# Forward DFT of the depthwise convolution on windows 0 to 3: F32R high/low operands, mask-multiply windows, and re-homed buffers

A Trainium2 kernel in Tile, reviewed for correctness before it was run.

## The reference

~~~python
import jax, jax.numpy as jnp
from jax import lax
import numpy as np
D_MODEL = 1024
BATCH = 1
SEQ = 256
DEPTH = 2
GRID_W = 64
CTX_LEN = 256
N_MIXERS = 2
D_FF = 4 * D_MODEL
CONV_WIDTH = 31
CONV_DIM = D_MODEL
MLSTM_INNER = 2 * D_MODEL
MLSTM_HEADS = 4
MLSTM_HEAD_DIM = MLSTM_INNER // MLSTM_HEADS
QKV_CONV_WIDTH = 5
CHUNK = 128
N_A = (DEPTH + 1) // 2
N_B = DEPTH // 2
ALPHA = (2 * DEPTH) ** 0.25
BETA = (8 * DEPTH) ** -0.25
LN_EPS = 1e-5
kernel_name = 'hybrid_conformer_mlstm_dit_block'
def layer_norm(x, g, b):
    xf = x.astype(jnp.float32)
    mu = jnp.mean(xf, axis=-1, keepdims=True)
    var = jnp.mean(jnp.square(xf - mu), axis=-1, keepdims=True)
    return ((xf - mu) * lax.rsqrt(var + LN_EPS) * g.astype(jnp.float32) + b.astype(jnp.float32)).astype(x.dtype)
def adaln(cvec, w, b):
    return jnp.split(jax.nn.silu(cvec) @ w + b, 6, axis=-1)
def modulate(x, shift, scale):
    return x * (1 + scale) + shift
def dwconv(x, w):
    return lax.conv_general_dilated(x, w[:, None, :], window_strides=(1,), padding='SAME',
                                    dimension_numbers=('NWC', 'WIO', 'NWC'),
                                    feature_group_count=x.shape[-1])
def sq_relu_mlp(u, w1, w2):
    return jnp.square(jax.nn.relu(u @ w1)) @ w2
def conformer_conv(u, rows, w_pw1, b_pw1, w_dw, b_dw, ln_g, ln_b, w_pw2, b_pw2):
    a = u @ w_pw1 + b_pw1
    a = a[..., :CONV_DIM] * jax.nn.sigmoid(a[..., CONV_DIM:])
    bsz, s, ch = a.shape
    if rows is None:
        a = dwconv(a, w_dw)
    else:
        a = dwconv(a.reshape(bsz * rows, GRID_W, ch), w_dw).reshape(bsz, s, ch)
    a = jax.nn.silu(layer_norm(a + b_dw, ln_g, ln_b))
    return a @ w_pw2 + b_pw2
def mlstm_chunk_scan(q, k, v, i_pre, f_pre, state):
    bsz, nh, s, dh = q.shape
    nc = s // CHUNK
    def to_chunks(t):
        return jnp.moveaxis(t.reshape(bsz, nh, nc, CHUNK, *t.shape[3:]), 2, 0)
    lf = jax.nn.log_sigmoid(f_pre)
    lower = jnp.tril(jnp.ones((CHUNK, CHUNK), dtype=bool))
    def step(carry, xs):
        C, n, m = carry
        qc, kc, vc, ic, lfc = xs
        bcum = jnp.cumsum(lfc, axis=-1)
        dlog = bcum[..., :, None] - bcum[..., None, :] + ic[..., None, :]
        dlog = jnp.where(lower, dlog, -jnp.inf)
        inter = bcum + m[..., None]
        m_row = jnp.maximum(inter, jnp.max(dlog, axis=-1))
        scores = jnp.einsum('bhtd,bhsd->bhts', qc, kc) * jnp.exp(dlog - m_row[..., None])
        w_inter = jnp.exp(inter - m_row)
        num = jnp.einsum('bhts,bhsd->bhtd', scores, vc) + w_inter[..., None] * jnp.einsum('bhtd,bhde->bhte', qc, C)
        den = jnp.sum(scores, axis=-1) + w_inter * jnp.einsum('bhtd,bhd->bht', qc, n)
        h = num / jnp.maximum(jnp.abs(den), jnp.exp(-m_row))[..., None]
        b_last = bcum[..., -1]
        dk = b_last[..., None] - bcum + ic
        m_new = jnp.maximum(b_last + m, jnp.max(dk, axis=-1))
        wk = jnp.exp(dk - m_new[..., None])[..., None] * kc
        decay = jnp.exp(b_last + m - m_new)
        C_new = decay[..., None, None] * C + jnp.einsum('bhsd,bhse->bhde', wk, vc)
        n_new = decay[..., None] * n + jnp.sum(wk, axis=2)
        return (C_new, n_new, m_new), h
    state, h = lax.scan(step, state, (to_chunks(q), to_chunks(k), to_chunks(v), to_chunks(i_pre), to_chunks(lf)))
    h = jnp.moveaxis(h, 0, 2).reshape(bsz, nh, s, dh)
    return h, state
def mlstm_features(u, w_up, w_conv, b_conv, w_q, w_k, w_v, w_gate, b_gate, w_o, b_o):
    up = u @ w_up
    xm, z = up[..., :MLSTM_INNER], up[..., MLSTM_INNER:]
    xc = jax.nn.silu(dwconv(xm, w_conv) + b_conv)
    q, k, v = xc @ w_q, xc @ w_k, xm @ w_v
    gates = jnp.concatenate([q, k, v], axis=-1) @ w_gate + b_gate
    o = jax.nn.sigmoid(xm @ w_o + b_o)
    return xc, z, q, k, v, gates, o
def to_heads(t):
    bsz, s, _ = t.shape
    return jnp.transpose(t.reshape(bsz, s, MLSTM_HEADS, MLSTM_HEAD_DIM), (0, 2, 1, 3)).astype(jnp.float32)
def bidir_scan(feats, states):
    _, _, q, k, v, gates, _ = feats
    qh = to_heads(q)
    kh = to_heads(k) * (MLSTM_HEAD_DIM ** -0.5)
    vh = to_heads(v)
    g = jnp.moveaxis(gates.astype(jnp.float32), -1, 1)
    i_f, f_f, i_b, f_b = jnp.split(g, 4, axis=1)
    h_f, st_f = mlstm_chunk_scan(qh, kh, vh, i_f, f_f, states[0])
    flip = lambda t: jnp.flip(t, axis=2)
    h_b, st_b = mlstm_chunk_scan(flip(qh), flip(kh), flip(vh), flip(i_b), flip(f_b), states[1])
    return h_f, flip(h_b), (st_f, st_b)
def mlstm_output(feats, h_f, h_b, gn_g, skip, w_down):
    xc, z, _, _, _, _, o = feats
    bsz, s, _ = o.shape
    from_heads = lambda t: jnp.transpose(t, (0, 2, 1, 3)).reshape(bsz, s, MLSTM_INNER)
    of = o.astype(jnp.float32)
    hsum = of[..., :MLSTM_INNER] * from_heads(h_f) + of[..., MLSTM_INNER:] * from_heads(h_b)
    hh = hsum.reshape(bsz, s, MLSTM_HEADS, MLSTM_HEAD_DIM)
    mu = jnp.mean(hh, axis=-1, keepdims=True)
    var = jnp.mean(jnp.square(hh - mu), axis=-1, keepdims=True)
    hn = ((hh - mu) * lax.rsqrt(var + LN_EPS)).reshape(bsz, s, MLSTM_INNER) * gn_g.astype(jnp.float32)
    y = (hn.astype(xc.dtype) + skip * xc) * jax.nn.silu(z)
    return y @ w_down
def mlstm_mixer(u, uc, need_ctx, w_up, w_conv, b_conv, w_q, w_k, w_v, w_gate, b_gate, w_o, b_o, gn_g, skip, w_down):
    p_in = (w_up, w_conv, b_conv, w_q, w_k, w_v, w_gate, b_gate, w_o, b_o)
    bsz = u.shape[0]
    zero_state = (jnp.zeros((bsz, MLSTM_HEADS, MLSTM_HEAD_DIM, MLSTM_HEAD_DIM), jnp.float32),
                  jnp.zeros((bsz, MLSTM_HEADS, MLSTM_HEAD_DIM), jnp.float32),
                  jnp.zeros((bsz, MLSTM_HEADS), jnp.float32))
    fc = mlstm_features(uc, *p_in)
    hf_c, hb_c, ctx_states = bidir_scan(fc, (zero_state, zero_state))
    fl = mlstm_features(u, *p_in)
    hf, hb, _ = bidir_scan(fl, ctx_states)
    y = mlstm_output(fl, hf, hb, gn_g, skip, w_down).astype(u.dtype)
    yc = mlstm_output(fc, hf_c, hb_c, gn_g, skip, w_down).astype(u.dtype) if need_ctx else None
    return y, yc
def setup_inputs(seed: int = 0) -> dict:
    key = jax.random.key(seed)
    ks = iter(jax.random.split(key, 48))
    def nrm(shape, scale):
        return jax.random.normal(next(ks), shape, jnp.float32) * scale
    D, E, H = D_MODEL, MLSTM_INNER, MLSTM_HEADS
    i_bias = nrm((N_B, 2, H), 0.1)
    f_bias = jnp.linspace(3.0, 6.0, H)[None, None, :] + nrm((N_B, 2, H), 0.1)
    b_gate = jnp.concatenate([i_bias[:, 0], f_bias[:, 0], i_bias[:, 1], f_bias[:, 1]], axis=-1)
    return {
        'x': nrm((BATCH, SEQ, D), 1.0),
        'c': nrm((BATCH, D), 1.0),
        'ctx': nrm((BATCH, CTX_LEN, D), 1.0),
        'c_ctx': nrm((D,), 1.0),
        'ada_w': nrm((DEPTH, D, 6 * D), 0.5 * D ** -0.5),
        'ada_b': nrm((DEPTH, 6 * D), 0.02),
        'ln1_g': 1.0 + nrm((DEPTH, D), 0.05),
        'ln1_b': nrm((DEPTH, D), 0.02),
        'ln2_g': 1.0 + nrm((DEPTH, D), 0.05),
        'ln2_b': nrm((DEPTH, D), 0.02),
        'mlp_w1': nrm((DEPTH, D, D_FF), D ** -0.5),
        'mlp_w2': nrm((DEPTH, D_FF, D), BETA * D_FF ** -0.5),
        'conv_w_pw1': nrm((N_A, D, 2 * CONV_DIM), D ** -0.5),
        'conv_b_pw1': nrm((N_A, 2 * CONV_DIM), 0.02),
        'conv_w_dw': nrm((N_A, CONV_WIDTH, CONV_DIM), CONV_WIDTH ** -0.5),
        'conv_b_dw': nrm((N_A, CONV_DIM), 0.02),
        'conv_ln_g': 1.0 + nrm((N_A, CONV_DIM), 0.05),
        'conv_ln_b': nrm((N_A, CONV_DIM), 0.02),
        'conv_w_pw2': nrm((N_A, CONV_DIM, D), BETA * CONV_DIM ** -0.5),
        'conv_b_pw2': nrm((N_A, D), 0.02),
        'ml_w_up': nrm((N_B, D, 2 * E), D ** -0.5),
        'ml_w_conv': nrm((N_B, QKV_CONV_WIDTH, E), QKV_CONV_WIDTH ** -0.5),
        'ml_b_conv': nrm((N_B, E), 0.02),
        'ml_w_q': nrm((N_B, E, E), E ** -0.5),
        'ml_w_k': nrm((N_B, E, E), E ** -0.5),
        'ml_w_v': nrm((N_B, E, E), E ** -0.5),
        'ml_w_gate': nrm((N_B, 3 * E, 4 * H), (3 * E) ** -0.5),
        'ml_b_gate': b_gate,
        'ml_w_o': nrm((N_B, E, 2 * E), E ** -0.5),
        'ml_b_o': nrm((N_B, 2 * E), 0.02),
        'ml_gn_g': 1.0 + nrm((N_B, E), 0.05),
        'ml_skip': 1.0 + nrm((N_B, E), 0.05),
        'ml_w_down': nrm((N_B, E, D), BETA * E ** -0.5),
    }
def reference(x, c, ctx, c_ctx, ada_w, ada_b, ln1_g, ln1_b, ln2_g, ln2_b, mlp_w1, mlp_w2,
              conv_w_pw1, conv_b_pw1, conv_w_dw, conv_b_dw, conv_ln_g, conv_ln_b, conv_w_pw2, conv_b_pw2,
              ml_w_up, ml_w_conv, ml_b_conv, ml_w_q, ml_w_k, ml_w_v, ml_w_gate, ml_b_gate, ml_w_o, ml_b_o,
              ml_gn_g, ml_skip, ml_w_down):
    rows = x.shape[1] // GRID_W
    h, hc = x, ctx
    for i in range(DEPTH):
        need_ctx = i < DEPTH - 1
        j = i // N_MIXERS
        sh1, sc1, g1, sh2, sc2, g2 = adaln(c[:, None, :], ada_w[i], ada_b[i])
        csh1, csc1, cg1, csh2, csc2, cg2 = adaln(c_ctx, ada_w[i], ada_b[i])
        u = modulate(h, sh1, sc1)
        uc = modulate(hc, csh1, csc1)
        if i % N_MIXERS == 0:
            cp = (conv_w_pw1[j], conv_b_pw1[j], conv_w_dw[j], conv_b_dw[j], conv_ln_g[j], conv_ln_b[j],
                  conv_w_pw2[j], conv_b_pw2[j])
            y = conformer_conv(u, rows, *cp)
            yc = conformer_conv(uc, None, *cp) if need_ctx else None
        else:
            y, yc = mlstm_mixer(u, uc, need_ctx, ml_w_up[j], ml_w_conv[j], ml_b_conv[j], ml_w_q[j], ml_w_k[j],
                                ml_w_v[j], ml_w_gate[j], ml_b_gate[j], ml_w_o[j], ml_b_o[j], ml_gn_g[j],
                                ml_skip[j], ml_w_down[j])
        h = layer_norm(ALPHA * h + g1 * y, ln1_g[i], ln1_b[i])
        h = layer_norm(ALPHA * h + g2 * sq_relu_mlp(modulate(h, sh2, sc2), mlp_w1[i], mlp_w2[i]), ln2_g[i], ln2_b[i])
        if need_ctx:
            hc = layer_norm(ALPHA * hc + cg1 * yc, ln1_g[i], ln1_b[i])
            hc = layer_norm(ALPHA * hc + cg2 * sq_relu_mlp(modulate(hc, csh2, csc2), mlp_w1[i], mlp_w2[i]),
                            ln2_g[i], ln2_b[i])
    return h
_drawn_inputs = setup_inputs
def setup_inputs(seed=0):
    import zlib
    import numpy as np
    out = dict(_drawn_inputs(seed))
    spreads = {}
    factors = {'ada_b': 3.146,
     'conv_b_pw1': 8.0,
     'conv_b_dw': 8.0,
     'conv_ln_g': 8.0,
     'conv_ln_b': 22.548,
     'conv_b_pw2': 8.0,
     'ml_b_conv': 8.0,
     'ml_b_o': 25.839,
     'ml_gn_g': 28.757,
     'ml_skip': 27.235}
    for name, (base, spread) in spreads.items():
        noise = np.random.default_rng([zlib.crc32(name.encode()), seed]).standard_normal(out[name].shape)
        drawn = base * np.exp(spread * noise) if base else spread * noise
        out[name] = __import__('jax').numpy.asarray(drawn.astype(out[name].dtype))
    for name, factor in factors.items():
        out[name] = (out[name] * factor).astype(out[name].dtype)
    return out
~~~

## The kernel before

This version passed the check below.

Parts that the change does not touch are left out, as marked.

~~~python
from contextlib import ExitStack, nullcontext
import concourse.bass as bass
import concourse.tile as tile
from concourse import mybir
from concourse.masks import make_identity, make_lower_triangular, make_upper_triangular
from concourse._compat import with_exitstack
F32 = mybir.dt.float32
F32R = mybir.dt.float32r
I32 = mybir.dt.int32
AF = mybir.ActivationFunctionType
ALU = mybir.AluOpType
P = 128
D = 1024
DT = D // P
E = 2048
ET = E // P
FF = 4096
T = 512
C = 256
H = 4
DH = E // H
NTAP = 31
L = 128
QTAP = 5
ALPHA = 4.0 ** 0.25
EPS = 1e-5
NEG = -1e30
NW = 4
# ... lines 29 to 41 left out
_VECS = [
# ... lines 43 to 49 left out
_OFF = {}
# ... lines 51 to 54 left out
NV = _n
SIN = [0.04908738521150206, -1.9713259752628328e-05, 2.375024666952367e-09, -1.362541721690793e-13,
       4.5547093986116045e-18, -9.525127885874304e-23]
MAGIC = 1.5 * 2.0 ** 23
@with_exitstack
def hybrid_kernel(ctx: ExitStack, tc: tile.TileContext, xT, vecs_d, taps_d, bdw_d, ada0_w, ada_w, adaT_w, adaU_w, wg_d, pw1a, pw1, pw2, w1_0, w2_0,
                  w1_1, w2_1, up_x, up_z, wv, wo, bo_d, wk, wq, wqT, wdown, rows_d, out):
    nc = tc.nc
    PSUM = bass.MemoryType.PSUM
    con = ctx.enter_context(tc.tile_pool(name="con", bufs=1))
    wp = ctx.enter_context(tc.tile_pool(name="wp", bufs=1))
    tp = ctx.enter_context(tc.tile_pool(name="tp", bufs=1))
    xp = ctx.enter_context(tc.tile_pool(name="xp", bufs=1))
    pp = ctx.enter_context(tc.tile_pool(name="pp", bufs=1, space=PSUM))
    dp = ctx.enter_context(tc.tile_pool(name="dp", bufs=1, space=bass.MemoryType.DRAM))
# ... lines 70 to 73 left out
    def tmp(tag, dt=F32):
        return tp.tile([P, T], dt, tag=tag, name=nm(tag), bufs={"E": 4, "S": 2, "L": 2, "F": 1}[tag])
    def maker(pool, tag, bufs):
        def make(dt=F32):
            return pool.tile([P, T], dt, tag=tag, name=nm(tag), bufs=bufs)
        return make
    X = maker(xp, "x", DT)
    def psum(tag="mm"):
        return pp.tile([P, 512], F32, tag=tag, name=nm(tag), bufs={"mm": 3, "ln": 2, "fl": 1, "cv": 2}[tag])
    phase = []
    def open_pool(name):
        cm = tc.tile_pool(name=name, bufs=1)
# ... lines 86 to 89 left out
    vecs = con.tile([P, NV], F32, name="vecs")
# ... lines 91 to 98 left out
    HL = L // 2
    exact = dict(channel_multiplier=0, allow_small_or_imprecise_dtypes=True)
    pc = con.tile([P, 8], F32, name="pc")
# ... lines 102 to 106 left out
    ident = con.tile([P, P], F32, name="ident")
    make_identity(nc, ident)
    ones_r = con.tile([P, P], F32R, name="ones")
    ones = ones_r.bitcast(F32)
    nc.vector.memset(ones, 1.0)
    inv_h = con.tile([P, P], F32, name="inv_h")
    nc.vector.memset(inv_h, 1.0 / DH)
    inv_c = con.tile([P, 1], F32, name="inv_c")
    nc.vector.memset(inv_c, 1.0 / D)
    eps = con.tile([P, 1], F32, name="eps")
    nc.vector.memset(eps, EPS)
    def raw_load(src):
        raw = wp.tile([P, 2048], F32, tag="raw", name=nm("raw"), bufs=3)
        loaded[0] = nc.sync.dma_start(raw[:, :src.shape[-1]], src).ins
        return raw
    loaded = [None]
    def split(hi, lo, src):
        c = nc.scalar.copy(hi, src)
        lastsub[0] = nc.vector.tensor_tensor(lo, src, hi.bitcast(F32), op=ALU.subtract).ins
# ... lines 126 to 128 left out
    def split_w(src, make=None):
# ... lines 130 to 137 left out
        hi = wp.tile([P, 1024], F32R, tag="wh", name=nm("wh"), bufs=NW)[:, :n]
        lo = wp.tile([P, 1024], F32R, tag="wl", name=nm("wl"), bufs=NW)[:, :n]
# ... lines 140 to 283 left out
    cs = con.tile([P, DT, 48], F32, name="cs")
    nc.vector.memset(cs, 0.0)
    ada = [con.tile([P, 48, 2], F32, name=f"ada{l}") for l in range(2)]
# ... lines 287 to 294 left out
    def ada_fold(sb, n, nu=1, tag="fl"):
# ... lines 296 to 301 left out
        return tr
    def ada_load(l, u, make=None, halves=(0, 1)):
        ts = []
        for half in halves:
# ... lines 306 to 314 left out
    class Ada:
# ... lines 316 to 331 left out
        def end(self):
            nu, o = self.nu, _OFF[f"ada_b{self.l}"][0] + 4 * self.u0
            tr = ada_fold(self.sb, 512, nu)
            nc.vector.tensor_tensor(
                ada[self.l][:, 4 * self.u0:4 * (self.u0 + nu), :].rearrange("p (v b) s -> p b v s", b=4),
                tr[:, 0:8 * nu].rearrange("p (b v s) -> p b v s", b=4, s=2),
                vecs[:, o:o + 4 * nu].rearrange("p (v b o) -> p b v o", b=4, o=1).broadcast_to([P, 4, nu, 2]), op=ALU.add)
    class AdaV:
        def __init__(self, l, units, streams, rows=()):
            self.l, self.units, self.streams, self.i, self.acc = l, list(units) + list(rows), streams, 0, []
            self.ncol, self.loads = len(units), []
        def step(self):
            n, kt = divmod(self.i - len(self.loads), DT)
            if n == len(self.units):
                return
            w = self.loads.pop(0) if self.loads else self.load()
            if self.i < DT * len(self.units):
                self.loads.append(self.load())
            if n < self.ncol:
# ... lines 351 to 362 left out
        def load(self):
            n, kt = divmod(self.i, DT)
            u = self.units[n]
            w = adp.tile([P, 512], F32, tag="ar", name=nm("ar"), bufs=2)
# ... lines 367 to 370 left out
        def row(self, i, dst):
            parts = tmp("E", F32R), tmp("E", F32R)
            split(*parts, self.acc[i])
            ps = psum(("mm", "fl")[i])
            for k, part_ in enumerate(parts):
                nc.tensor.matmul(ps, ones_r, part_, start=k == 0, stop=k == 1)
            with tc.high_priority(-300):
# ... lines 378 to 381 left out
    def comb(l, gname, bname, sc, sh, streams=(0, 1)):
        ca = con.tile([P, 2, DT], F32, name=nm("ca"))
        cb = con.tile([P, 2, DT], F32, name=nm("cb"))
# ... lines 385 to 389 left out
    def alpha_cols(gname, bname):
        t = con.tile([P, 2, DT], F32, name=nm("al"))
# ... lines 392 to 395 left out
    LO, HI = slice(0, C), slice(C, T)
    HALVES = [(0, LO), (1, HI)]
    class Norm:
        def __init__(self, n, bufs):
            self.n, self.ts, self.i = n, [], 0
            self.acc, self.k, self.s2 = bufs
        def add(self, t):
            if t is self.ts[0]:
                d_ = con.tile([P, 1], F32, name=nm("warm"))
                nc.scalar.activation(d_, eps, AF.Sqrt)
            elif t is self.ts[1]:
                nc.vector.tensor_tensor(self.acc, self.ts[0], t, op=ALU.add)
            else:
                nc.vector.tensor_tensor(self.acc, self.acc, t, op=ALU.add)
        def mean(self):
            kp = psum("ln")[:, :self.n]
            nc.tensor.matmul(kp, inv_h, self.acc, start=True, stop=True)
            nc.scalar.copy(self.k, kp)
        def feed(self, t):
            self.ts.append(t)
            if len(self.ts) <= 4:
                self.add(t)
                return
            if len(self.ts) == 5:
                self.mean()
            for x_ in self.ts[self.i:]:
                self.shift(x_)
        square = "L"
        def shift(self, t):
# ... lines 425 to 432 left out
            if self.i == 5:
                nc.vector.tensor_tensor(self.acc, self.ts[4], t, op=ALU.add)
            elif self.i > 5:
                nc.vector.tensor_tensor(self.acc, self.acc, t, op=ALU.add)
            self.i += 1
        def finish(self):
# ... lines 439 to 445 left out
            mv = con.tile([P, 2 * nb], F32, name=nm("lc"))
            nc.vector.tensor_copy(mv, ps[:, :2 * nb])
            mu, ms = mv[:, :nb], mv[:, nb:]
            m2 = con.tile([P, nb], F32, name=nm("lc"))
# ... lines 450 to 452 left out
            rn = con.tile([P, 2 * nb], F32, name=nm("lc"))
# ... lines 454 to 458 left out
            self.rstd, self.nmr = ps[:, :n], ps[:, n:2 * n]
        def apply(self, f, sl=slice(None)):
            t = self.ts[f][:, sl]
            nc.vector.tensor_tensor(t, t, self.rstd[:, sl], op=ALU.mult)
            nc.vector.tensor_tensor(t, t, self.nmr[:, sl], op=ALU.add)
# ... lines 464 to 482 left out
    def affine_split(hi, lo, src, ca, cb, f, shared=False, after=None):
        t = tmp("S")
        for s, sl in HALVES:
# ... lines 486 to 488 left out
            else:
                lastaff[0] = nc.scalar.activation(hi[:, sl], src[:, sl], AF.Identity, scale=ca[:, s, f:f + 1],
                                                  bias=cb[:, s, f:f + 1]).ins
        with tc.issue_after(after()) if after is not None else nullcontext():
            for s, sl in HALVES:
                nc.vector.tensor_scalar(t[:, sl], src[:, sl], ca[:, s, f:f + 1], cb[:, s, f:f + 1],
# ... lines 495 to 497 left out
    U = maker(qa, "u", 3 * DT)
    padp = open_pool("pads")
    F = maker(padp, "F", 5)
    x, u = [], []
# ... lines 502 to 504 left out
    sc1 = con.tile([P, 2, DT], F32, name="sc1p")
    sh1 = con.tile([P, 2, DT], F32, name="sh1p")
    o0 = _OFF["ada_b0"][0]
    st = {}
    def start0(f):
        t = X()
        raw = wp.tile([P, 2048], F32, tag="raw", name=nm("raw"), bufs=3)
# ... lines 512 to 525 left out
    def start1(f, then=lambda: None):
        if f:
            with tc.issue_after(st[f][2]), tc.issue_after(lastaff[0]):
                w = split_w(st[f][0][:, 0:KO0 * P])
        tr = ada_fold(st[f][1], 2 * P, tag="ln")
        then()
        with tc.issue_after(lastsub[0]) if f else nullcontext():
            nc.vector.tensor_scalar(sh1[:, :, f], tr[:, 0:2], vecs[:, o0 + f:o0 + f + 1], None, op0=ALU.add)
            sc_ = nc.vector.tensor_scalar(sc1[:, :, f], tr[:, 2:4], vecs[:, o0 + DT + f:o0 + DT + f + 1], 1.0,
                                          op0=ALU.add, op1=ALU.add)
        u.append((U(F32R), U(F32R)))
# ... lines 537 to 550 left out
    tab = padp.tile([P, 3 * L], F32, name="tab")
    F0, G1, G2 = [tab[:, i * L:(i + 1) * L] for i in range(3)]
    WCS = padp.tile([P, 2, L], F32, name="WCS")
    HCS = padp.tile([P, 4, 2, C], F32, name="HCS")
    def sines(t_, tz, sq_, keep=lambda o: o, mid=None, last=None):
# ... lines 556 to 561 left out
        keep(nc.vector.tensor_scalar(tz, sq_, SIN[5], None, op0=ALU.mult))
        if mid is not None:
            mid()
        for k in (4, 3, 2, 1):
            keep(nc.vector.scalar_tensor_tensor(tz, tz, SIN[k], sq_, op0=ALU.add, op1=ALU.mult))
        if last is not None:
            last(tz)
        return keep(nc.vector.scalar_tensor_tensor(t_, tz, SIN[0], t_, op0=ALU.add, op1=ALU.mult))
    def taps(banks):
        for i in range(2):
            for g_, ps in enumerate(banks):
                r_ = slice(32 * g_, 32 * g_ + NTAP)
                tc.keep_in_program_order(nc.tensor.matmul(ps[:, i * C:(i + 1) * C], WCS[r_, i, :], bdw[r_, 0:C], start=True,
                                                          stop=True, tile_position=(32 * g_, 0)))
    def taps_out(banks):
        for g_ in (2, 3, 0, 1):
            lastaff[0] = tc.keep_in_program_order(nc.scalar.copy(HCS[:, g_].rearrange("p i c -> p (i c)"), banks[g_])).ins
    keep = tc.keep_in_program_order
    bdw = padp.tile([P, D], F32, name="bdw")
    keep(nc.vector.tensor_scalar(gt, p_, 15.5, 1.0 / 32, op0=ALU.subtract, op1=ALU.mult))
    keep(nc.vector.tensor_scalar(gt, gt, MAGIC, MAGIC, op0=ALU.add, op1=ALU.subtract))
    keep(nc.vector.scalar_tensor_tensor(p15, gt, -32.0, p_, op0=ALU.mult, op1=ALU.add))
    keep(nc.vector.tensor_scalar(p15, p15, float(NTAP // 2), None, op0=ALU.subtract))
    keep(nc.vector.tensor_scalar(WCS[:, 0, 0:HL + 1], fe[:, 0:HL + 1], p15, None, op0=ALU.mult))
    keep(nc.vector.tensor_scalar(WCS[:, 1, 0:HL + 1], fe[:, 0:HL + 1], p15, -L / 4, op0=ALU.mult, op1=ALU.add))
    sgc = con.tile([P, 2 * DT], F32, name="sgc")
# ... lines 588 to 598 left out
    with tc.issue_after(wsin.ins):
        fold = con.tile([P, 16], F32, name="fold")
# ... lines 601 to 611 left out
    def part(ms, k, f=0):
        for m in ms:
            w_, x_ = kcol(st[f], m), u[f]
            keep(nc.tensor.matmul(ps0[m], w_[k == 1], x_[k == 2], start=k == 0 and f == 0, stop=False))
    part((0, 1), 0)
    part((0, 1), 1)
# ... lines 618 to 648 left out
    foldg = con.tile([P, 16], F32, name="foldg")
# ... lines 650 to 656 left out
    fj, jj = ij[:, 0:L], ij[:, L:2 * L]
    nc.gpsimd.iota(fj[:, 0:HL + 1], [[1, HL + 1]], base=0, **exact)
    nc.gpsimd.iota(fj[:, HL + 1:L], [[1, HL - 1]], base=1, **exact)
    nc.gpsimd.iota(jj, [[1, L]], base=0, **exact)
    nc.vector.tensor_scalar(gt, p_, float(HL), None, op0=ALU.is_gt)
    nc.vector.scalar_tensor_tensor(fp, gt, -float(HL), p_, op0=ALU.mult, op1=ALU.add)
    nc.vector.tensor_scalar(ph1, gt, -L / 4, None, op0=ALU.mult)
    nc.vector.tensor_scalar(ph2, gt, -L / 4, L / 4, op0=ALU.mult, op1=ALU.add)
    nc.vector.tensor_scalar(F0, fj, p_, None, op0=ALU.mult)
    nc.vector.tensor_scalar(G1, jj, fp, ph1, op0=ALU.mult, op1=ALU.add)
    nc.vector.tensor_scalar(G2, jj, fp, ph2, op0=ALU.mult, op1=ALU.add)
    nc.vector.tensor_scalar(F0[:, HL + 1:L], F0[:, HL + 1:L], -L / 4, None, op0=ALU.add)
    sines(tab[:, 0:3 * L], *[F()[:, :3 * L] for _ in range(2)])
    (nc.vector.tensor_scalar(z0, p_, 0.0, None, op0=ALU.is_equal))
    (nc.vector.tensor_scalar(cf, p_, float(HL), None, op0=ALU.is_equal))
    (nc.vector.tensor_tensor(cf, cf, z0, op=ALU.add))
    (nc.vector.tensor_scalar(cf, cf, -1.0 / L, 2.0 / L, op0=ALU.mult, op1=ALU.add))
    nc.vector.tensor_scalar(tab[:, L:3 * L], tab[:, L:3 * L], cf, None, op0=ALU.mult)
    def masked(name, zero):
        t = padp.tile([P, L], F32, name=name)
        nc.gpsimd.tensor_copy(t, F0)
        for a_, b_ in zero:
            nc.gpsimd.memset(t[a_:b_, :], 0.0)
        return t
    ge32 = masked("ge32", [(0, 32)])
    lt32 = masked("lt32", [(32, 64), (64, 128)])
    ge96 = masked("ge96", [(0, 64), (64, 96)])
    WIN = [[(F0[0:96, :], 0)], [(ge32, 0), (lt32, 1)], [(ge96, 0), (F0[0:96, :], 1)], [(ge32, 1)]]
    with tc.issue_after(lastload[0]):
        nc.sync.dma_start(bdw, bdw_d.broadcast_to([P, D]))
    behind.__exit__(None, None, None)
    later.__exit__(None, None, None)
    def gate_w(part, t):
        t3 = t.rearrange("p (k c) -> p k c", c=32)
        raw = raw_load(wg_d[part])
        nc.gpsimd.memset(t, 0.0)
        nc.vector.tensor_copy(t3[:, :, 0:16], raw[:, 0:256].rearrange("p (k c) -> p k c", c=16))
        return t3
    wgp = [gate_w(0, qa.tile([P, T], F32, name="wgq0")),
           con.tile([P, T], F32, name="wgq").rearrange("p (k c) -> p k c", c=32)]
    nc.gpsimd.memset(wgp[1], 0.0)
    wqs = []
    def wgq_load():
        g = len(wqs)
        kt, n = (0, 4, 8, 13)[g], (4, 4, 5, 3)[g]
        blocks = []
        for k in range(n):
            ts = [tmp("E") if k == n - 1 and g > 1 else U() for _ in range(4)]
            for i, t in enumerate(ts):
                nc.sync.dma_start(t, wqT[kt + k][:, i * 512:(i + 1) * 512])
            blocks.append((kt + k, ts))
        wqs.append(blocks)
    def wgq_group(g):
        if g == 0:
            wqs_ps.append(psum("fl"))
        for kt, blocks in wqs[g]:
            for i, b in enumerate(blocks):
                a = nc.tensor.matmul(wqs_ps[0][32 * i:32 * i + 32, :], wgp[0][:, kt, :], b,
                                     start=kt == 0, stop=kt == ET - 1, tile_position=(0, 32 * i))
        return a.ins
    wqs_ps = []
    def wgq_copy():
        wqs_ps.append(tmp("F"))
        nc.scalar.copy(wqs_ps[1], wqs_ps[0])
    def wgq_last():
        qsb = wqs_ps[1]
# ... lines 723 to 727 left out
    def rows_tile():
        return xp.tile([P, 2, D], F32, tag="res", name=nm("res"), bufs=1)
    A = padp.tile([P, 4, D], F32, name="A")
    a_dr = [dp.tile([P, 4, 2 * P], F32, name=f"a_dr{h}") for h in range(2)]
    Y = [[U() for _ in range(2)] for _ in range(4)]
    bst = con.tile([P, 4, 2, 6], F32, name="bst")
    hold, mark = {}, {}
    def pw1_epi(m, ps):
        f, gate = m // 2, m % 2 == 0
        if gate:
            sg = tmp("E")
            mark["gate"] = nc.scalar.activation(sg, ps, AF.Sigmoid, bias=V("b_pw1", DT + f)).ins
            hold[f] = sg
            return
        a = hold.pop(f)
        nc.vector.scalar_tensor_tensor(a, ps, V("b_pw1", f), a, op0=ALU.add, op1=ALU.mult)
        if f == 2:
            turns.append(lambda: turn(f, a))
        elif f % 4 > 1:
            turn(f, a)
        else:
            vturn3(f, a)
    turns, three = [], []
    def vturn3(f, a):
        h, m = divmod(f, 4)
        if m == 0:
            three.append(rows_tile().rearrange("p a b -> p (a b)")[:, 0:8 * P].rearrange("p (t q m j) -> p t q m j", q=4, m=2, j=32))
        vk = three[-1]
        nc.vector.transpose(vk[:, :, :, m, :], a)
        if m == 1:
            for r in range(4):
                nc.scalar.dma_start(a_dr[h][:, :, r * 64:r * 64 + 64].rearrange("(q j) t x -> j t q x", j=32),
                                    vk[32 * r:32 * r + 32].rearrange("j t q m i -> j t q (m i)"))
            if h == 0:
                with tc.issue_after(loaded[0]):
                    nc.sync.dma_start(A[:, :, 0:2 * P], a_dr[0])
    def turn(f, a):
        tr = psum("ln")
        for b in range(4):
            mark["tr"] = nc.tensor.transpose(tr[:, b * P:(b + 1) * P], a[:, b * P:(b + 1) * P], ident).ins
        nc.scalar.copy(A[:, :, f * P:(f + 1) * P], tr.rearrange("p (b c) -> p b c", b=4))
        if f == 3:
            with tc.issue_after(mark["tr"]):
                ada_g1.mm(first, range(4, 8))
            for tt in range(2):
                whole(tt, [psum() for _ in range(2)])
    def whole(tt, xfs, wait=False):
        fwd(0, tt, xfs)
        products(0, tt)
        products(0, tt)
        if not wait:
            back(0, tt, psum("cv"))
    ps_ = {}
    def fwd(h, tt, xfs):
        sl = slice(h * 512, (h + 1) * 512)
        ps_[tt] = [], list(xfs[::-1])
        for b in (1, 0) if tt < 2 else (0, 1):
            if tt < 2:
                w_ = WIN[2 * tt + b]
                for i, (fm, t) in enumerate(w_):
                    a = nc.tensor.matmul(xfs[b], fm, A[0:fm.shape[0], t, sl], start=i == 0, stop=i == len(w_) - 1)
            else:
                def half_():
                    r = slice(64 * b, 64 * b + 64)
                    return nc.tensor.matmul(xfs[b], F0[r, :], A[r, tt, sl], start=True, stop=True,
                                            tile_position=(64 * b, 0))
                if b == 0:
                    a = lead = half_()
                else:
                    with tc.issue_after(lead.ins):
                        a = half_()
        mark["fwd", tt] = a.ins
    def products(h, tt):
        done, todo = ps_[tt]
        xf3 = todo.pop(0).rearrange("p (g c) -> p g c", g=2)
        p1, p2 = [F() if h == 0 or tt % 2 else tmp("E") for _ in range(2)]
        nc.vector.tensor_tensor(p1.rearrange("p (g c) -> p g c", g=2), xf3, HCS[:, 2 * h:2 * h + 2, 0, :], op=ALU.mult)
        mark["pr", tt] = nc.vector.tensor_tensor(p2.rearrange("p (g c) -> p g c", g=2), xf3, HCS[:, 2 * h:2 * h + 2, 1, :], op=ALU.mult).ins
        done.insert(0, (p1, p2))
    def back(h, tt, o):
        sl = slice(h * 512, (h + 1) * 512)
        for i in (0, 1) if h else (1, 0):
            g_ = (G1, G2)[i]
            for b in (0, 1):
                r = 64 * b
                def inv():
                    return nc.tensor.matmul(o[r:r + 64, :], g_[:, r:r + 64], ps_[tt][0][b][i], start=i == 1 - h, stop=i == h,
                                            tile_position=(0, r))
                if b == 0:
                    lead = inv()
                else:
                    with tc.issue_after(lead.ins):
                        inv()
        nc.vector.tensor_tensor(Y[tt][h], o, bdw[:, sl], op=ALU.add)
        nc.vector.bn_stats(bst[:, tt, h, :], Y[tt][h])
    def token_norm(pair):
        mv = con.tile([P, 2, 4], F32, name=nm("mv"))
# ... lines 825 to 858 left out
    def pw1_next(m, ps):
        while turns:
            turns.pop(0)()
        if m == 3:
            first.extend(ada_load(0, 4))
            with tc.issue_after(lastmm[0]):
                ada_g1.mm(first, range(4))
# ... lines 866 to 871 left out
            with tc.issue_after(loaded[0]):
                c_rows(crow)
        if 8 <= m <= 11:
            unit9_step(m - 8)
        if m == 11:
            rest.extend(ada_load(0, 6, halves=(1,)))
            with tc.issue_after(lastmm[0]):
                ada_s2.mm(half + rest, range(4))
            with tc.issue_after(mark["gate"]):
                nc.scalar.activation(warm, eps, AF.Sqrt)
        if m in (5, 6):
            with tc.issue_after(lastmm[0]):
                back(0, m - 3, psum("cv"))
        with tc.issue_after(lastsub[0]) if m in (7, 9) else nullcontext():
            pw1_epi(m + KO0, ps)
        if m == 8:
            with tc.issue_after(mark["gate"]):
                nc.scalar.dma_start(A[:, :, 512:512 + 2 * P], a_dr[1])
        if m == 4:
            blocks = ada_load(0, 5)
            with tc.issue_after(lastmm[0]):
                ada_g1.mm(blocks)
        if m in (4, 5):
            whole(m - 2, [psum(), psum("ln")], True)
        if m == 5:
            ada_g1.end()
        if m == 8:
            for i, tag in enumerate("SLSL"):
                half.append(tmp(tag))
                with tc.issue_after(lastload[0]):
                    nc.sync.dma_start(half[i], ada_w[0, 6, 0, :, i * 512:(i + 1) * 512])
        if m == 10:
            pw2_raw.extend(raw_load(pw2[g, 0]) for g in range(2))
    c_dr = dp.tile([2, D], F32, name="c_dr")
    def c_rows(dst):
        for k in range(4):
            mark["rows"] = nc.sync.dma_start(dst[k // 2][k % 2], c_dr[k // 2:k // 2 + 1, k % 2 * 512:k % 2 * 512 + 512].broadcast_to([P, 512])).ins
# ... lines 909 to 913 left out
    def unit9_step(k):
        if k % 2 == 0:
            with tc.issue_after(mark["rows"]):
                raw = raw_load(adaU_w[k // 2])
            unit9[:] = [tmp("E")] + [raw[:, i * 512:(i + 1) * 512] for i in range(4)]
        for i in range(2):
            n = k % 2 * 2 + i
            for s_ in range(2):
                row_sum(0, 36 + k, s_, i, unit9[n + 1], unit9[n + s_])
    def fill_end():
        ada_mm(ada_s2.ps, second, 1, False, True, range(4, 8))
        ada_s2.sb = tmp("F")
        nc.scalar.copy(ada_s2.sb, ada_s2.ps)
    first, half, rest = [], [], []
    warm = con.tile([P, 1], F32, name="warm")
    gemm(pw1, range(6), u, T, pw1_next, pre=pre1, ahead=True)
    for g in range(2):
        pre_pw2(g)
    last = ada_load(0, 8)
    second = ada_load(0, 7, U)
    with tc.issue_after(mark["tr"]):
        ada_mm(ada_s2.ps, half + rest, 0, False, False, range(4, 8))
    for tt in range(2):
        fwd(1, tt, [psum() for _ in range(2)])
    cv = [psum("cv") for _ in range(2)]
    products(1, 0)
    products(1, 0)
    with tc.issue_after(mark["fwd", 1]):
        back(1, 0, cv[0])
    products(1, 1)
    products(1, 1)
    xb = [psum() for _ in range(2)]
    fwd(1, 2, xb)
    with tc.issue_after(mark["fwd", 2]):
        back(1, 1, cv[1])
    products(1, 2)
    token_norm(0)
    with tc.issue_after(mark["fwd", 2]):
        ada_mm(ada_s2.ps, last, 2, False, False)
        ada_mm(ada_s2.ps, second, 1, False, False, range(4))
    lead2 = [psum(), psum("cv")]
    sact = {0: [], 1: []}
    def silu(s):
        apply_norm(s, 0)
        for f in range(DT):
            if f % 2 == 0:
                tr = psum("ln")
                if s == 0 and f == 4:
                    with tc.issue_after(mark["turn", 3]):
                        fill_end()
                for i in (1, 3, 0, 2):
                    k = f + i // 2
                    with tc.issue_after(mark_unit[0].ins) if s == 0 and f == 4 else nullcontext():
                        mark["turn", k] = nc.tensor.transpose(tr[:, i * P:(i + 1) * P],
                                                              Y[2 * s + i % 2][k // 4][:, k % 4 * P:k % 4 * P + P], ident).ins
            y = tmp("S")[:, LO]
            nc.scalar.activation(y, tr[:, f % 2 * C:f % 2 * C + C], AF.Silu, scale=V("cln_g", f),
                                 bias=V("cln_b", f))
            t = U(F32R)
            cast = split(t[:, LO], t[:, HI], y)
            sact[s].append((t[:, LO], t[:, HI]))
            if f == 0:
# ... lines 976 to 993 left out
    HD = maker(hp, "hid", 2 * DT)
    lnp = norm_pair(maker(hp, "ln", 3))
    gb = con.tile([P, 2, DT], F32, name="gb")
# ... lines 997 to 1003 left out
    def ln1_half(s, sl):
        lnp[s].finish()
        if not cab:
            cab.extend(comb(0, "ln1_g0", "ln1_b0", "sc2", "sh2"))
        if s == 0:
# ... lines 1009 to 1024 left out
    side = silu(1)
    for i, _ in enumerate(gemm2_steps(pw2, range(4), sact, HALVES, pw2_epi, HD, ko=4, pre=pre2, two=lead2)):
        if i == 0:
            ada_s2.end()
        for _ in range(Z.nsilu):
            next(side, None)
    def mlp(w1, w2, uu, res, n, g2, feed, hmake, after, each1=None, each=None, keep=None, pre=None):
        def part(c):
            hid = {}
            def e1(m, ps, s=None, sl=slice(0, n)):
                r, q = tmp("E")[:, :ps.shape[-1]], tmp("E")[:, :ps.shape[-1]]
                mark["relu"] = nc.scalar.activation(r, ps, AF.Relu).ins
                nc.vector.tensor_tensor(q, r, r, op=ALU.mult)
                if m not in hid:
                    if n == T:
                        hid[m] = hmake(F32R), hmake(F32R)
                    else:
                        t = hmake(F32R)
                        hid[m] = t[:, :n], t[:, n:2 * n]
                split(hid[m][0][:, sl], hid[m][1][:, sl], q)
                if each1:
                    each1(c, m, s)
# ... lines 1047 to 1052 left out
            after(c)
            def e2(m, ps, s=None, sl=slice(0, n)):
                for s_, g, sl_ in g2:
                    if s is None or s == s_:
                        p_ = ps if s is not None else ps[:, sl_]
                        nc.vector.scalar_tensor_tensor(res[m][:, sl_], p_, g[:, m:m + 1], res[m][:, sl_],
                                                       op0=ALU.mult, op1=ALU.add)
                if c == 3:
# ... lines 1061 to 1077 left out
    t = hp.tile([P, D], F32, name="crow")
# ... lines 1079 to 1096 left out
    AGAIN = [4, 5, 6, 7, 0, 1, 2, 3]
    def feed0(m, s):
        sl = HALVES[s][1]
        lns[s].feed(x[m][:, sl])
        if len(lns[s].ts) == DT:
            lns[s].finish()
            if not cab1:
                cab1.extend(comb(1, "ln2_g0", "ln2_b0", "sc1", "sh1"))
            if s == 1:
# ... lines 1106 to 1121 left out
    XM = maker(qc, "xm", 16)
    def B(name):
        return qc.tile([P, 2, C + 8], F32, tag="pad", name=nm(name), bufs=4)
    v_dr = [dp.tile([P, 4, DH], F32, name=f"v_dr{h}") for h in range(H)]
    zs_dr = [dp.tile([P, 8, C], F32, name=f"zs_dr{h}") for h in range(H)]
    xc_dr = [dp.tile([P, 4, T], F32, name=f"xc_dr{m}") for m in range(4)]
    xl_dr = [dp.tile([P, 8, C], F32, name=f"xl_dr{m}") for m in range(2)]
# ... lines 1129 to 1132 left out
    side = u1_half(0)
    for i, _ in enumerate(gemm_steps(up_z, range(8), [[t[:, HI] for t in u1[f]] for f in range(DT)], C, z_epi, ko=3,
                                   spare={3: "cv", 4: "cv"}, ahead=True)):
        if i % Z.nz == 0:
# ... lines 1137 to 1139 left out
    r_dr = dp.tile([P, 2, D], F32, name="r_dr")
# ... lines 1141 to 1153 left out
    def x_epi(m, ps):
        pad = B("pad5")
        nc.gpsimd.memset(pad[:, :, 0:2], 0.0)
        nc.gpsimd.memset(pad[:, :, C + 2:C + 4], 0.0)
        mid = pad[:, :, 2:C + 2]
        nc.scalar.copy(mid, s2_(ps))
        nc.scalar.dma_start(xl_dr[m // 8][:, m % 8, :], pad[:, 1, 2:C + 2])
        hi, lo = XM(F32R), (X if m % 2 else U)(F32R)
        nc.scalar.copy(hi, ps)
        nc.vector.tensor_tensor(s2_(lo), mid, s2_(hi.bitcast(F32)), op=ALU.subtract)
        xm.append((hi, lo))
# ... lines 1165 to 1177 left out
    def gate_acc(j, w, t, last=False):
        a = nc.tensor.matmul(gps[32 * j:32 * j + 32, :], w, t, start=j not in seen, stop=last,
                         tile_position=(0, 32 * j), skip_group_check=True)
        seen.add(j)
        return a.ins
    wgv = gate_w(2, qc.tile([P, T], F32, name="wgv"))
    vts, vturn = [], []
    def v_epi(m, ps):
        vt = B("vt").rearrange("p a b -> p (a b)")[:, :T]
        nc.scalar.copy(vt, ps)
        vts.append(vt)
        if m % 2 == 0:
            flush()
        late.append(lambda: v_out(m, vt))
    def v_out(m, vt):
# ... lines 1193 to 1204 left out
        if m % 4 == 3:
            for q in range(4):
                r = slice(32 * q, 32 * q + 32)
                nc.scalar.dma_start(v_dr[m // 4][:, :, q * P:(q + 1) * P].rearrange("(q i) b x -> i b q x", i=32),
                                    vk[r].rearrange("i (b q) m j -> i b q (m j)", b=4))
# ... lines 1210 to 1214 left out
    def xc_load(m0):
        rx = raw_load(xc_dr[m0 // 4].rearrange("p b c -> p (b c)"))
        make = U if m0 < 12 else XC
        for j in range(4):
            ts = make(F32R), make(F32R)
            for s, sl in HALVES:
                split(ts[s][:, LO], ts[s][:, HI], rx[:, j * T + sl.start:j * T + sl.stop])
            xcs.append(ts)
    vstep = 0
    for _ in gemm_steps(wv, range(8), xm, T, v_epi):
# ... lines 1225 to 1240 left out
    XC, RR = maker(qd, "xc", 8), maker(qd, "rr", 4)
# ... lines 1242 to 1245 left out
    rk = qd.tile([P, 16, 16], F32, name="rk")
    nc.sync.dma_start(rk, wg_d[1].rearrange("p (k c) -> p k c", c=16))
    S = {}
    xcl = [(t[1],) for t in xcs]
    QW = C + 16
    def queries(h):
        qq = []
        def q_epi(m, ps):
            if m < 2:
                flush()
            t = qd.tile([P, 2, QW], F32R, tag="qq", name=nm("qq"), bufs=8)
            split(t[:, 0, :C], t[:, 1, :C], joined(ps))
            split(t[:, 0, C:], t[:, 1, C:], rk[:, 4 * h + m, :])
            qq.append((t[:, 0, :], t[:, 1, :]))
        for i, _ in enumerate(gemm_steps(wq, range(2 * h, 2 * h + 2), xcl, T, q_epi, pre=preq)):
            if i % 2:
                ada_n2.step()
        return qq
    def pair(p):
# ... lines 1265 to 1268 left out
        def scores(n):
            while len(todo) > n:
                m, r = todo.pop(0)
                for b in range(4):
# ... lines 1273 to 1305 left out
    NG = 36
    def gcol(d, h):
        return 32 * d + h
    tri = con.tile([P, 2, P], F32, name="tri")
# ... lines 1310 to 1312 left out
    acol = con.tile([P, 4, NG], F32, name="acol")
    negm = con.tile([NG, C], F32, name="negm")
    ng_dr = dp.tile([NG, C], F32, name="ng_dr")
    guard = con.tile([P, 2, NG], F32, name="guard")
# ... lines 1317 to 1399 left out
    mask = qe.tile([P, 2, 2, P], F32, name="mask")
# ... lines 1401 to 1403 left out
    XL, OG, PW = maker(qe, "xl", ET), maker(qe, "og", 13), maker(qe, "pw", 14)
    BO, ES = [lambda n_=n_, w_=w_, b_=b_: qe.tile([P, 2, w_], F32, tag=n_, name=nm(n_), bufs=b_) for n_, w_, b_ in (("bo", C, 1), ("es", C, 1))]
    BLK = [slice(0, P), slice(P, C)]
# ... lines 1407 to 1409 left out
    HF = [slice(0, 512), slice(512, 1024)]
    G1 = rows(qe.tile([P, D], F32, name="G1"), rows_d[0:1])
    R = rows_tile()
# ... lines 1413 to 1453 left out
    def denominators(h):
# ... lines 1455 to 1458 left out
        rden[h] = rd = con.tile([P, 2, 2], F32, name=nm("rden"))
# ... lines 1460 to 1507 left out
    def attend(h):
# ... lines 1509 to 1511 left out
        st_, mv = con.tile([P, 2, 6], F32, name=nm("gst")), con.tile([P, 2, 4], F32, name=nm("gmv"))
        hs = []
        for t in range(2):
            for d in range(2):
# ... lines 1516 to 1522 left out
                if h not in rden:
                    denominators(h)
                    if h == H - 1:
                        with tc.issue_after(mark["abs"]):
                            nc.scalar.activation(con.tile([P, 1], F32, name=nm("warm")), eps, AF.Sqrt)
# ... lines 1528 to 1624 left out
    def residual(t, hf, ps, G):
# ... lines 1626 to 1628 left out
        if hf == 0:
            nst[t] = con.tile([P, 2, 6], F32, name=nm("st")), con.tile([P, 4], F32, name=nm("mv"))
# ... lines 1631 to 1671 left out
    fold_r = con.tile([P, 16], F32R, name="fold_r")
# ... lines 1673 to 1679 left out
    def lows(y, t, g_):
        for i in range(4):
            f = 4 * g_ + i
            nc.vector.tensor_tensor(u2[f][:, C + t * P:C + (t + 1) * P], y[:, i * P:(i + 1) * P],
                                    u2[f].bitcast(F32)[:, BLK[t]], op=ALU.subtract)
    def ln1(tr, t, g_, vector=False, low=True, y=None, blocks=range(4)):
        ts = BLK[t]
        y = y or tmp("SL"[vector])
# ... lines 1688 to 1724 left out
    HD, WX = maker(qf, "hid", 2 * DT), maker(qf, "wx", 16)
    G2, GA, BA, GN, BN = G5 = [qf.tile([P, D], F32, name=f"row{i}") for i in range(5)]
# ... lines 1727 to 1763 left out
    def quarter(q, ps=None):
# ... lines 1765 to 1767 left out
        if q == 0:
            nst[1] = con.tile([P, 4, 6], F32, name=nm("st")), con.tile([P, 4], F32, name=nm("mv"))
        return nc.vector.bn_stats(nst[1][0][:, q, :], R[:, 1, sl]).ins
    acc = None
    for c in range(4):
# ... lines 1773 to 1811 left out
        if last:
            nc.scalar.activation(con.tile([P, 1], F32, name=nm("warm")), eps, AF.Sqrt)
# ... lines 1814 to 1840 left out
def _layout(np, i):
# ... lines 1842 to 1856 left out
    vec = {
# ... lines 1858 to 1863 left out
        "b_gate": np.tile(g["ml_b_gate"][0], (P, 4)),
# ... lines 1865 to 1901 left out
_NAMES = ["xT", "vecs_d", "taps_d", "bdw_d", "ada0_w", "ada_w", "adaT_w", "adaU_w", "wg_d", "pw1a", "pw1", "pw2", "w1_0", "w2_0", "w1_1", "w2_1", "up_x",
          "up_z", "wv", "wo", "bo_d", "wk", "wq", "wqT", "wdown", "rows_d"]
def kernel(**inputs):
# ... lines 1905 to 1911 left out
    for name in _NAMES:
        arr = arrays[name]
        args.append(nc.dram_tensor(name, arr.shape, _mybir.dt.from_np(arr.dtype), kind="ExternalInput").ap())
    o = nc.dram_tensor("out_0", (C, D), _mybir.dt.float32, kind="ExternalOutput").ap()
# ... lines 1916 to 1920 left out
~~~

## The change

The forward transform for the windows that straddle token tiles ran as plain F32 matmuls. The change runs it as three F32R products (high·high, low·high, high·low) accumulated in PSUM. The DFT table is split once, and its masked copies come from per-partition 0/1 columns on VectorE instead of GpSimd copies and memsets. Token tiles 0 and 1 are split as they arrive, into spare `U` tiles. Half of the `second` prefetch moves to the `F` tiles, and the half-window order for `h == 1` is changed to suit.

~~~diff
--- before.py
+++ after.py
@@ -671,18 +671,22 @@
     (nc.vector.tensor_scalar(cf, p_, float(HL), None, op0=ALU.is_equal))
     (nc.vector.tensor_tensor(cf, cf, z0, op=ALU.add))
     (nc.vector.tensor_scalar(cf, cf, -1.0 / L, 2.0 / L, op0=ALU.mult, op1=ALU.add))
     nc.vector.tensor_scalar(tab[:, L:3 * L], tab[:, L:3 * L], cf, None, op0=ALU.mult)
-    def masked(name, zero):
-        t = padp.tile([P, L], F32, name=name)
-        nc.gpsimd.tensor_copy(t, F0)
-        for a_, b_ in zero:
-            nc.gpsimd.memset(t[a_:b_, :], 0.0)
-        return t
-    ge32 = masked("ge32", [(0, 32)])
-    lt32 = masked("lt32", [(32, 64), (64, 128)])
-    ge96 = masked("ge96", [(0, 64), (64, 96)])
-    WIN = [[(F0[0:96, :], 0)], [(ge32, 0), (lt32, 1)], [(ge96, 0), (F0[0:96, :], 1)], [(ge32, 1)]]
+    FH, FL = [padp.tile([P, L], F32R, name=n_) for n_ in ("FH", "FL")]
+    split(FH, FL, F0)
+    mc = padp.tile([P, 3], F32, name="mc")
+    for i_, c_ in enumerate((31.5, 95.5)):
+        nc.vector.tensor_scalar(mc[:, i_:i_ + 1], p_, c_, None, op0=ALU.is_gt)
+    nc.vector.tensor_scalar(mc[:, 2:3], mc[:, 0:1], -1.0, 1.0, op0=ALU.mult, op1=ALU.add)
+    def masked(name, i_):
+        ts = [padp.tile([P, L], F32R, name=name + n_) for n_ in "hl"]
+        for t, f_ in zip(ts, (FH, FL)):
+            nc.vector.tensor_scalar(t, f_.bitcast(F32), mc[:, i_:i_ + 1], None, op0=ALU.mult)
+        return ts
+    ge32, ge96, lt32 = [masked(n_, i_) for i_, n_ in enumerate(("ge32", "ge96", "lt32"))]
+    F96 = [FH[0:96, :], FL[0:96, :]]
+    WIN = [[(F96, 0)], [(ge32, 0), (lt32, 1)], [(ge96, 0), (F96, 1)], [(ge32, 1)]]
     with tc.issue_after(lastload[0]):
         nc.sync.dma_start(bdw, bdw_d.broadcast_to([P, D]))
     behind.__exit__(None, None, None)
     later.__exit__(None, None, None)
@@ -746,9 +750,16 @@
         elif f % 4 > 1:
             turn(f, a)
         else:
             vturn3(f, a)
-    turns, three = [], []
+    turns, three, aparts = [], [], {}
+    def a_parts(h):
+        if h not in aparts:
+            aparts[h] = [[U(F32R) for _ in range(2)] for _ in range(2)]
+        return aparts[h]
+    def a_split(h):
+        for t in range(2):
+            split(*[a_[t][:, 0:2 * P] for a_ in a_parts(h)], A[:, t, h * 512:h * 512 + 2 * P])
     def vturn3(f, a):
         h, m = divmod(f, 4)
         if m == 0:
             three.append(rows_tile().rearrange("p a b -> p (a b)")[:, 0:8 * P].rearrange("p (t q m j) -> p t q m j", q=4, m=2, j=32))
@@ -760,13 +771,17 @@
                                     vk[32 * r:32 * r + 32].rearrange("j t q m i -> j t q (m i)"))
             if h == 0:
                 with tc.issue_after(loaded[0]):
                     nc.sync.dma_start(A[:, :, 0:2 * P], a_dr[0])
+                a_split(0)
     def turn(f, a):
         tr = psum("ln")
         for b in range(4):
             mark["tr"] = nc.tensor.transpose(tr[:, b * P:(b + 1) * P], a[:, b * P:(b + 1) * P], ident).ins
-        nc.scalar.copy(A[:, :, f * P:(f + 1) * P], tr.rearrange("p (b c) -> p b c", b=4))
+        sl = slice(f % 4 * P, f % 4 * P + P)
+        for t in range(2):
+            split(*[a_[t][:, sl] for a_ in a_parts(f // 4)], tr[:, t * P:(t + 1) * P])
+        nc.scalar.copy(A[:, 2:4, f * P:(f + 1) * P], tr[:, 2 * P:4 * P].rearrange("p (b c) -> p b c", b=2))
         if f == 3:
             with tc.issue_after(mark["tr"]):
                 ada_g1.mm(first, range(4, 8))
             for tt in range(2):
@@ -780,19 +795,21 @@
     ps_ = {}
     def fwd(h, tt, xfs):
         sl = slice(h * 512, (h + 1) * 512)
         ps_[tt] = [], list(xfs[::-1])
-        for b in (1, 0) if tt < 2 else (0, 1):
+        a = None
+        for b in (0, 1) if tt > 1 and h == 0 else (1, 0):
             if tt < 2:
-                w_ = WIN[2 * tt + b]
+                w_ = [(fm[k], a_parts(h)[q][t]) for k, q in ((0, 0), (1, 0), (0, 1)) for fm, t in WIN[2 * tt + b]]
                 for i, (fm, t) in enumerate(w_):
-                    a = nc.tensor.matmul(xfs[b], fm, A[0:fm.shape[0], t, sl], start=i == 0, stop=i == len(w_) - 1)
+                    with tc.issue_after(a.ins) if a else nullcontext():
+                        a = nc.tensor.matmul(xfs[b], fm, t[0:fm.shape[0], :], start=i == 0, stop=i == len(w_) - 1)
             else:
                 def half_():
                     r = slice(64 * b, 64 * b + 64)
                     return nc.tensor.matmul(xfs[b], F0[r, :], A[r, tt, sl], start=True, stop=True,
                                             tile_position=(64 * b, 0))
-                if b == 0:
+                if b == h:
                     a = lead = half_()
                 else:
                     with tc.issue_after(lead.ins):
                         a = half_()
@@ -886,8 +903,9 @@
             pw1_epi(m + KO0, ps)
         if m == 8:
             with tc.issue_after(mark["gate"]):
                 nc.scalar.dma_start(A[:, :, 512:512 + 2 * P], a_dr[1])
+            a_split(1)
         if m == 4:
             blocks = ada_load(0, 5)
             with tc.issue_after(lastmm[0]):
                 ada_g1.mm(blocks)
@@ -928,10 +946,10 @@
     warm = con.tile([P, 1], F32, name="warm")
     gemm(pw1, range(6), u, T, pw1_next, pre=pre1, ahead=True)
     for g in range(2):
         pre_pw2(g)
+    second = ada_load(0, 7, F, (0,)) + ada_load(0, 7, U, (1,))
     last = ada_load(0, 8)
-    second = ada_load(0, 7, U)
     with tc.issue_after(mark["tr"]):
         ada_mm(ada_s2.ps, half + rest, 0, False, False, range(4, 8))
     for tt in range(2):
         fwd(1, tt, [psum() for _ in range(2)])
~~~

## The check

The check is the build for the chip, then a run in the instruction-level simulator with its race detector on. The run must end, and the outputs must be finite and agree with the reference within bounds. The ways it can end:

A. it passes
B. a data race: two accesses to the same memory (SBUF, PSUM or DRAM) that nothing orders, a PSUM bank conflict among them
C. a semaphore race: a wait that different increments can meet, or an increment or clear that is not ordered with a wait and can change what the wait sees
D. deadlock or hang: instructions wait on each other for ever, whether the build finds the cycle, the simulator stops, or the run times out
E. NaN or inf turns up in an output or on the way
F. wrong values: finite, but they differ from the reference by more than the check allows
G. a read of memory that was never written or still holds another tile's data, or an access out of bounds
H. the build refuses the kernel: no space, an operand or instruction that the hardware rules do not allow, or a check of the builder such as low-precision accumulation
I. the chip stops the program with an error

## The review, before the run

**Least trusted: the `F` and `mm` slots after the pw1 gemm.** `F` has 5 slots. `ada_load(0, 7, F, (0,))` should take 4 of them: `half` shows four 512-column blocks per half. They are freed only by `ada_mm(ada_s2.ps, second, 1, False, False, range(4))`, which PE may issue only after `mark["fwd", 2]`. `products(1, 1)` also wants four `F` tiles. Its first product takes slot 5 and the second waits.

`mm` has 3 slots, first written in the order x1, x0, y1, y0, then the `xb` tiles. `products(1, 0)` uses `E` and frees x1 and x0. y1 and y0 stay held because `products(1, 1)` is stuck, so only one slot is left for `xb`.
- With the old order (0, 1), `xb[0]` would take that slot. `xb[1]` would then wait on y1, which closes a cycle.
- The new order is (1, 0) for `h == 1`, so `xb[1]` is written first. `products(1, 2)` pops `xb[1]` first, because `todo` is `xfs[::-1]`, and it writes `E` tiles.
- Those `E` slots are freed by `back(1, 0)`, which waits only on `fwd(1, 1)`. The slot then passes to `xb[0]`, `mark["fwd", 2]` issues, `ada_mm` frees `F`, and `products(1, 1)` continues.

This needs VectorE work to pass a blocked instruction. Nothing shown pins those products in order. `ada_mm(last, ...)` comes first in the same PSUM group and waits only on raw loads.

**`U` slots (24).** During the gemm: `u` 16, `a_parts(0)` 4, `Y[.][0]` 4, exactly 24. `a_parts(1)` is first written at m = 8, after `fwd(0, 0)` and `fwd(0, 1)` have released `a_parts(0)`. After the gemm 16 come back. The remaining `second` half (4), `Y[.][1]` (4) and the first `silu` outputs (8) fit. `fill_end` reads blocks 4 to 7, which are in `U`, not in `padp`.

**Coverage of the new tiles.** Columns 0:256 come from `a_split(h)`, and 256:512 from `turn` with `f % 4` equal to 2 and 3. All 512 columns are written before `fwd`. `A[:, 0:2, 256:512]` and its `h == 1` twin are no longer written by `turn`. For the transform, tiles 0 and 1 of `A` are now read only in `a_split`, on the columns the DMA filled. `A[:, 2:4]` still takes PSUM blocks 2 and 3.

**Indices.** `a_parts(h)[q][t]` is [high/low][token tile], as `split(*[a_[t]...])` fills it. `ge32, ge96, lt32` matches the enumerate order. Thresholds 31.5 and 95.5 and `1 - mc[:, 0:1]` reproduce the old zeroed rows. `F0` is not scaled by `cf`; only `tab[:, L:3 * L]` is.

**Accumulation.** Each `xfs[b]` gets 3 or 6 matmuls with one start and one stop. The `issue_after(a.ins)` chain follows code order. In the halves, `b == h` names the leader first in both orders.

**Dtypes and numerics.** Every new F32R operand is written through an F32R tile by ScalarE or VectorE. A multiply by 0 or 1 is exact. The dropped low·low term is the usual one for this scheme. K = 96 was already used in F32; F32R at 96 rows is new, and nothing shown forbids it.

**PSUM.** `split` in `turn` reads `tr` from ScalarE and VectorE. The Trainium skill's page "PSUM — Partial Sum Buffer" counts even two reads of one bank by different engines as a collision. Tile serialises same-bank pairs of two different engines within one tile, as here on `tr`. The subtract has one PSUM input, which is legal.

**`lastsub` edges.** `split` now updates `lastsub` in more places. The edges always point to instructions already traced; they can delay work.

**Space.** `padp` grows by five 512-byte tiles per partition plus `mc`. The total is not visible; a small overflow risk remains.

Chances: A 0.79, B 0.02, C 0.01, D 0.08, E 0.01, F 0.03, G 0.01, H 0.04, I 0.01.

Forecast: A.

## The result

The version deadlocked.

~~~text
DeadlockException: Deadlock detected!
Tile F_248_1323 (needed by I-1325, InstTensorTensor from kernel.py::822) is waiting for a slot of tag 'F' of pool 'pads' (bufs=5); all of that tag's slots are held by F_227_1260, F_228_1262, F_229_1264, F_230_1266, F_247_1322.
Tile mm_251_1330 (needed by I-1333, InstMatmult from kernel.py::809) is waiting for a slot of tag 'mm' of pool 'pp' (bufs=3); all of that tag's slots are held by mm_239_1295, mm_240_1296, mm_252_1331.
Tile raw_324_1761 (needed by I-1762, InstDMACopy from kernel.py::120) is waiting for a slot of tag 'raw' of pool 'wp' (bufs=3); all of that tag's slots are held by raw_235_1276, raw_236_1278, raw_297_1635.
If the tiles on a line above must be live at the same time, raise bufs= for their tag or give some of them another tag.
  line 1934, in kernel: with _tile.TileContext(nc) as tc:
~~~

## The repair

A later version passed the same check. Against the failing version:

~~~diff
--- before.py
+++ after.py
@@ -944,37 +944,37 @@
         nc.scalar.copy(ada_s2.sb, ada_s2.ps)
     first, half, rest = [], [], []
     warm = con.tile([P, 1], F32, name="warm")
     gemm(pw1, range(6), u, T, pw1_next, pre=pre1, ahead=True)
     for g in range(2):
         pre_pw2(g)
     second = ada_load(0, 7, F, (0,)) + ada_load(0, 7, U, (1,))
     last = ada_load(0, 8)
     with tc.issue_after(mark["tr"]):
-        ada_mm(ada_s2.ps, half + rest, 0, False, False, range(4, 8))
+        ada_mm(ada_s2.ps, second, 1, False, False, range(4))
     for tt in range(2):
         fwd(1, tt, [psum() for _ in range(2)])
     cv = [psum("cv") for _ in range(2)]
     products(1, 0)
     products(1, 0)
     with tc.issue_after(mark["fwd", 1]):
         back(1, 0, cv[0])
     products(1, 1)
     products(1, 1)
     xb = [psum() for _ in range(2)]
     fwd(1, 2, xb)
     with tc.issue_after(mark["fwd", 2]):
         back(1, 1, cv[1])
     products(1, 2)
     token_norm(0)
     with tc.issue_after(mark["fwd", 2]):
+        ada_mm(ada_s2.ps, half + rest, 0, False, False, range(4, 8))
         ada_mm(ada_s2.ps, last, 2, False, False)
-        ada_mm(ada_s2.ps, second, 1, False, False, range(4))
     lead2 = [psum(), psum("cv")]
     sact = {0: [], 1: []}
     def silu(s):
         apply_norm(s, 0)
         for f in range(DT):
             if f % 2 == 0:
                 tr = psum("ln")
                 if s == 0 and f == 4:
                     with tc.issue_after(mark["turn", 3]):
~~~

## Which parts matter

Each of these was run through the same check:

- only the part of the repair at lines 953 to 953 (from `ada_mm(ada_s2.ps, half + rest, 0, False, False, range(4, 8))`) of the failing version: deadlocked, as before
- only the part of the repair at lines 970 to 971 (from `ada_mm(ada_s2.ps, last, 2, False, False)`) of the failing version: gave wrong values ("output 0 (1, 256, 1024): relative error 9.903e-02 (under 2e-2 is asked for); farthest at (0, 151, 568): -0.8485444188117981 for -2.6072633266448975")

## Why

**The fault.** The change moves half of the `second` prefetch into the `F` tag: `second = ada_load(0, 7, F, (0,)) + ada_load(0, 7, U, (1,))`. The read that releases those tiles stays where it was: `ada_mm(ada_s2.ps, second, 1, False, False, range(4))` under `tc.issue_after(mark["fwd", 2])`. `F` has 5 slots. `products(1, 1)` is called twice and takes two `F` tiles each time. It stands before `fwd(1, 2, xb)` in the code.

**Naming the tiles.** The counter in the tile names can be followed:
- `F_227` to `F_230` are four blocks of `second`; its `U` blocks take 231 to 234.
- `raw_235` and `raw_236` are `last`.
- 237 to 240 are the `mm` tiles of `fwd(1, 0)` and `fwd(1, 1)`.
- 241 and 242 are `cv`, and 243 to 246 are the `E` tiles of `products(1, 0)`.
- `F_247` and `F_248` belong to the first `products(1, 1)`; its second call has 249 and 250.
- `mm_251` and `mm_252` are `xb[0]` and `xb[1]`.

**The cycle.** In code order: the loads of `second`, `fwd(1, 1)`, `products(1, 1)`, `fwd(1, 2, xb)`, `products(1, 2)`, `ada_mm(... second ...)`.

1. The first `products(1, 1)` writes `F_247` into the fifth slot. Its second product, I-1325 at line 822, needs `F_248`. The earlier-written `F_227` to `F_230` hold the rest.
2. Those four are released only after the later `ada_mm` on `second`, which must follow `mark["fwd", 2]`. That mark is the last matmul of `fwd(1, 2)`, I-1333 at line 809.
3. I-1333 needs `mm_251`. Two of the three `mm` slots hold the earlier `mm_239` and `mm_240`, which the stuck `products(1, 1)` calls must still read. The third holds `mm_252`, written first because `h == 1` takes `b` in the order (1, 0).

So I-1325 waits for the `ada_mm`, that waits for I-1333, and I-1333 waits for an `mm` slot, which I-1325 and its successors would free and which `products(1, 2)` did not free either. The version before kept `second` in `U`, so the four `F` tiles of `products(1, 1)` fitted in 5 slots.

The `raw` line is a consequence. `raw_235` and `raw_236` are read by `ada_mm(ada_s2.ps, last, ...)`, which stands behind the same mark.

**The repair.** It exchanges two calls. `ada_mm` on `second` moves ahead of `fwd(1, 0)`, behind the old `mark["tr"]`. `ada_mm` on `half + rest` moves behind `mark["fwd", 2]`. The four `F` slots are then released by work that does not depend on `products(1, 1)`. This removes the cycle, and the sum keeps all its terms.

The part runs agree:
- With only line 953 changed, the late read of `second` remains. The `F` tiles stay held, and it deadlocks as before.
- With only lines 970 to 971 changed, the late read is gone and so is the deadlock. But the blocks 0 to 3 product of `second` is missing and the blocks 4 to 7 product of `half + rest` is added twice. Hence the relative error of 9.903e-02.

The split DFT tables, the masks, `a_parts` and the (1, 0) order are untouched by the repair and pass with it.

**Not settled.** `products(1, 2)` would not release `mm_252`: `fwd(1, 3, xb)` writes the `xb` tiles again and `products(1, 3)` reads them; the tiles that `products(1, 2)` writes come from `E`. The message has no `E` line, and `mm_252` was never released. Whether VectorE reached those products past the blocked I-1325 is not shown. Whether `half + rest` also had to move late, or could stay early beside `second`, was not run.

## On a chip

This build gives the chip nothing to run, since the traceback ends at `with _tile.TileContext(nc) as tc:`, where the kernel is scheduled. The same circular wait written as semaphores would hang: the Trainium skill's page "Debugging Trainium Hangs" names an unsatisfiable set of dependencies or semaphore waits as a cause of kernel hangs. No run above shows it.

## The review in hindsight

The review found the exact place: four `F` slots held until after `mark["fwd", 2]`, `products(1, 1)` stuck on its second product, and one `mm` slot left for `xb`. It gave D only 0.08 and forecast A.

The step that went wrong is the escape: "`products(1, 2)` pops `xb[1]` first", and then "The slot then passes to `xb[0]`, `mark["fwd", 2]` issues". It assumed that `products(1, 2)` is the last use of `xb[1]`, but `fwd(1, 3, xb)` writes it again and `products(1, 3)` reads it. The review wrote another condition down, "This needs VectorE work to pass a blocked instruction", and closed it with "Nothing shown pins those products in order". Even if VectorE overtakes, `xb[1]` stays in use until `products(1, 3)`, so its slot cannot pass to `xb[0]`.

The code gave enough to doubt it. In code order both `products(1, 1)` calls come before `fwd(1, 2, xb)`, and `products(1, 2)` comes after. Four held slots plus four wanted ones exceed five, and the release lies behind a matmul that follows the waiter. The old order (0, 1) was called a closed cycle, yet with the new order `xb[0]` still needs a second `mm` slot while `xb[1]` is in use. The part on `raw` loads, "waits only on raw loads", also left out that `last` is itself behind `mark["fwd", 2]`; it stays behind that mark in the repair, which passes, so this did not decide the outcome.

## What to carry to other kernels

When a prefetch moves to another tag, count that tag's slots from the load to the last read, together with every tile the code writes between them. If that count exceeds the tag's `bufs` and the read sits behind an `issue_after` on work that itself waits for such a writer, by data or through slots, treat it as a cycle unless the code frees a slot earlier. Count a slot as freed only after the last access to its tile; here `xb` is used again by `fwd(1, 3, xb)`. When an accumulating call is moved to break a cycle, check that the call at its old place is gone and that every term is still added exactly once: here the part that left the old call in place deadlocked, and the part that dropped it without adding the new one gave wrong values.
